# A change to a kernel

A Trainium2 kernel in Tile for eight cores. Each change is traced through the code before it is run; then its result is given, and at the end why.

## The inputs

From the reference program:

~~~python
D_MODEL = 2048
BATCH = 1
SEQ = 256
DEPTH = 1
D_CONV = 512
N_CONV_GROUPS = 4
D_ATT = 1024
N_HEADS = 8
HEAD_DIM = 128
D_CFM = 512
N_CFM_GROUPS = 4
D_MIX = D_CONV + D_ATT + D_CFM
D_IN = 3 * D_CONV + 3 * D_ATT + 2 * D_CFM
SHORT_CONV_W = 3
CFM_CONV_W = 31
MOBA_BLOCK = 256
MOBA_TOPK = 3
Q_CHUNK = 64
N_GROUPS = 4
EXPERTS_PER_GROUP = 8
N_EXPERTS = N_GROUPS * EXPERTS_PER_GROUP
TOPK_IN_GROUP = 2
D_EXPERT = 512
ROW_BLOCK = 128
EPS = 1e-6
NEG = -1e30
kernel_name = 'hymba_parallel_conv_moba_conformer_hmoe'
_drawn_inputs = setup_float32
def setup_float32(seed: int = 0) -> dict:
    key = jax.random.key(0)
    ks = jax.random.split(key, 20)
    L, D = DEPTH, D_MODEL
    def nrm(k, shape, scale):
        return jax.random.normal(k, shape, jnp.float32) * scale
    return {
        'x': nrm(ks[0], (BATCH, SEQ, D), 1.0),
        'norm1_g': 1.0 + nrm(ks[1], (L, D), 0.01),
        'w_in': nrm(ks[2], (L, D, D_IN), D ** -0.5),
        'conv_a_w': nrm(ks[3], (L, SHORT_CONV_W, D_CONV), SHORT_CONV_W ** -0.5),
        'conv_c_w': nrm(ks[4], (L, CFM_CONV_W, D_CFM), CFM_CONV_W ** -0.5),
        'conv_c_b': nrm(ks[5], (L, D_CFM), 0.01),
        'ln_c_g': 1.0 + nrm(ks[6], (L, D_CFM), 0.01),
        'ln_c_b': nrm(ks[7], (L, D_CFM), 0.01),
        'w_out': nrm(ks[8], (L, D_MIX, D), D_MIX ** -0.5),
        'norm2_g': 1.0 + nrm(ks[9], (L, D), 0.01),
        'router_g_w': nrm(ks[10], (L, D, N_GROUPS), D ** -0.5),
        'router_g_b': nrm(ks[11], (L, N_GROUPS), 0.01),
        'router_e_w': nrm(ks[12], (L, D, N_EXPERTS), D ** -0.5),
        'router_e_b': nrm(ks[13], (L, N_EXPERTS), 0.01),
        'w_gate': nrm(ks[14], (L, N_EXPERTS, D, D_EXPERT), D ** -0.5),
        'w_up': nrm(ks[15], (L, N_EXPERTS, D, D_EXPERT), D ** -0.5),
        'w_down': nrm(ks[16], (L, N_EXPERTS, D_EXPERT, D), D_EXPERT ** -0.5),
        'final_g': 1.0 + nrm(ks[17], (D,), 0.01),
    }
def setup_float32(seed=0):
    import zlib
    import numpy as np
    out = dict(_drawn_inputs(seed))
    spreads = {}
    factors = {'norm1_g': 2.909,
     'conv_c_b': 3.441,
     'ln_c_g': 14.004,
     'ln_c_b': 49.054,
     'norm2_g': 3.218,
     'router_g_b': 8.883,
     'router_e_b': 19.693,
     'final_g': 180.779}
    for name, (base, spread) in spreads.items():
        noise = np.random.default_rng([zlib.crc32(name.encode()), seed]).standard_normal(out[name].shape)
        drawn = base * np.exp(spread * noise) if base else spread * noise
        out[name] = __import__('jax').numpy.asarray(drawn.astype(out[name].dtype))
    for name, factor in factors.items():
        out[name] = (out[name] * factor).astype(out[name].dtype)
    return out
def setup_inputs():
    return {k: jnp.asarray(v).astype(jnp.bfloat16) for k, v in setup_float32(0).items()}
~~~

## The kernel

This version passes the check below. Parts that the changes do not touch are left out, as marked.

~~~python
import ml_dtypes
import numpy as np
import concourse.bass as bass
from concourse import mybir
from concourse.libnrt import PhysicalAddress, get_dma_mask_from_physical, logical_to_physical_core_id
BF = mybir.dt.bfloat16
F16 = mybir.dt.float16
F32 = mybir.dt.float32
ALU = mybir.AluOpType
ACTF = mybir.ActivationFunctionType
AX = mybir.AxisListType
AXES = ("core_a", "core_b", "hbm")
EPS = 1e-6
C = 64
C0 = 64
NE = 4
NB = 3
def input_shard_spec():
    return {
        "conv_a_w": (None, None, AXES),
        "conv_c_w": (None, None, AXES),
        "conv_c_b": (None, AXES),
# ... lines 23 to 30 left out
    }
def _core_of_rank(arm, rank):
    phys = logical_to_physical_core_id(arm.logical - arm.logical % 8 + rank, arm.node_id_4)
    return PhysicalAddress.from_phys(phys), get_dma_mask_from_physical(arm.pa.phys, phys)
def _consts(nc):
    p = np.arange(128)
    ident = (p[:, None] == p[None, :]).astype(np.float32)
# ... lines 38 to 43 left out
    first = np.where(iota <= C0, iota, -1000.0)
# ... lines 45 to 63 left out
def kernel(tc, ins, outs):
# ... lines 65 to 69 left out
    def load(out_ap, in_ap, depth=5):
        i = sy.dma_start(out=out_ap, in_=in_ap)
        if len(stream) >= depth:
            tc.add_manual_dep(
                i.ins,
                stream[-depth].ins.name,
                mybir.DependencyInfo(mybir.DependencyClass.Sync, mybir.DependencyReason.DATA),
                reason="stream depth",
            )
        stream.append(i)
# ... lines 80 to 82 left out
    ):
        st_lg = cst.tile([128, 2, 37], F32, name="lg")
        xn_all = cst.tile([128, 2, 8, 256], BF, name="xn_all")
        identb = cst.tile([128, 128], BF, name="identb")
        tabb = cst.tile([128, 128 + 64 + 2 * C], BF, name="tabb")
        tabf = cst.tile([128, 256], F32, name="tabf")
        own = cst.tile([128, 2, 32], BF, name="own")
        slope = cst.tile([128, 1], F32, name="slope")
        gT2 = cst.tile([128, 16], F32, name="gT2")
        rbias = cst.tile([128, 36], BF, name="rbias")
        tri, sel, iota, iota_all = tabb[:, 0:128], tabb[:, 128:192], tabb[:, 192 : 192 + C], tabb[:, 192 + C : 192 + 2 * C]
        identf, grpf = tabf[:, 0:128], tabf[:, 128:256]
        gf = cst.tile([128, 512], BF, name="gf")
        onesb = cst.tile([128, 128], BF, name="onesb")
        onesf = cst.tile([128, 128], F32, name="onesf")
        act.dma_start(out=identb[:], in_=tab_i[:])
        x_sb = wp.tile([128, 2, 2048], BF, name="x_sb", tag="Xg0")
# ... lines 100 to 105 left out
        epst = cst.tile([128, 1], F32, name="epst")
        act.preload_act_table_set("natural_log_exp_and_others")
        pool_e.memset(epst[:], EPS)
        pool_e.memset(onesb[:], 1.0)
        def rsqrt(dst, src, scale, part=slice(0, 128)):
            act.activation(dst, src, ACTF.Ln, bias=epst[part], scale=scale)
            act.activation(dst, dst, ACTF.Exp, scale=-0.5)
        pool_e.memset(onesf[:], 1.0)
        def load_expert(e, slot):
# ... lines 115 to 118 left out
            for q in range(4):
                g = wp.tile([128, 4, 2, 512], BF, name="wgu", tag=f"{slot}g{q}")
# ... lines 121 to 125 left out
            for q in range(4):
                d = wp.tile([128, 4, 512], BF, name="wd", tag=f"{slot}d{q}")
# ... lines 128 to 134 left out
        with tc.sbuf_pool(name="pa", bufs=1) as pa, tc.psum_pool(name="psd", bufs=1) as pd, tc.psum_pool(name="psa", bufs=7) as psp:
            def bank():
                return psp.tile([128, 512], F32, name="bk", tag="bk")
            def bankb():
                return psp.tile([128, 1024], BF, name="bkb", tag="bk")
            ln_src = pa.tile([1, 512], F32, name="ln_src")
            ln_dst = pa.tile([8, 512], F32, name="ln_dst")
            ac_src = pa.tile([128, 2, 256], BF, name="ac_src")
            ac_dst = pa.tile([128, 8, 2, 256], BF, name="ac_dst")
            yb_src = pa.tile([128, 256], F16, name="yb_src")
            yb_dst = pa.tile([128, 8, 256], F16, name="yb_dst")
            st_src = pa.tile([128, 2, 37], F32, name="st_src")
            st_dst = pa.tile([128, 8, 2, 37], F32, name="st_dst")
            xn_src = pa.tile([128, 2, 256], BF, name="xn_src")
# ... lines 149 to 155 left out
            gv = pa.tile([16, 128], BF, name="gv")
            act.dma_start(out=gv[:], in_=ins["norm1_g"][0].rearrange("(k p) -> k p", p=128))
            win = ins["w_in"][0].rearrange("(k p) c -> p k c", p=128)
            w12 = wp.tile([128, 16, 256], BF, name="w12", tag="Xg3")
            wq = wp.tile([128, 16, 128], BF, name="wq", tag="Xd0")
            wk = wp.tile([128, 16, 128], BF, name="wk", tag="Xd1")
            wv = wp.tile([128, 16, 128], BF, name="wv", tag="Xd2")
            wb = wp.tile([128, 16, 64], BF, name="wb", tag="Xd3")
# ... lines 164 to 183 left out
            cw = pa.tile([31, 128], BF, name="cw")
# ... lines 185 to 187 left out
            cvec = pa.tile([128, 3], BF, name="cvec")
# ... lines 189 to 191 left out
            rw = pa.tile([128, 2, 36], BF, name="rw")
# ... lines 193 to 196 left out
            g2l = pa.tile([128, 18], BF, name="g2l")
# ... lines 198 to 202 left out
            gT = pa.tile([128, 16], F32, name="gT")
            cwT = pa.tile([128, 31], F32, name="cwT")
            cvf = pa.tile([128, 5], F32, name="cvf")
            R = pa.tile([128, 256], F32, name="R")
            hi = wp.tile([128, 16, 256], BF, name="hi", tag="Xg1")
            lo = wp.tile([128, 16, 256], BF, name="lo", tag="Xg2")
            scr = wp.tile([128, 2048], BF, name="scr", tag="Bd3")
            scr2 = wp.tile([128, 2048], BF, name="scr2", tag="Bd2")
            bias = pa.tile([128, 2, 256], F32, name="bias")
            g2f = pa.tile([128, 2], F32, name="g2f")
            rwg = pa.tile([128, 2, 36], F32, name="rwg")
            xl = pa.tile([128, 2, 256], BF, name="xl")
            xl_flat = xl[:].rearrange("p a b -> p (a b)")
            wac = pa.tile([128, 8, 256], BF, name="wac")
            wyb = pa.tile([128, 8, 256], BF, name="wyb")
# ... lines 218 to 223 left out
            def fpa(name, w=256):
                return pa.tile([128, w], F32, name=name)
            ms = tc.manual_schedule(engines={mybir.EngineType.PE, mybir.EngineType.Activation, mybir.EngineType.DVE, mybir.EngineType.Pool})
            ms.__enter__()
            cbuf = wp.tile([128, 4, 256], F32, name="cbuf", tag="Bd1")
            zbuf = wp.tile([128, 1024], F32, name="zbuf", tag="Bd0")
            zp, dr = zbuf[:, 0:286], zbuf[:, 512:768]
            pT = pa.tile([128, 2, 256], F32, name="pT")
# ... lines 232 to 244 left out
            dps = pd.tile([128, 512], F32, name="dps")
            def warm(n):
                for _ in range(n):
                    pe.matmul(dps[:, 0:128], onesb[:], onesb[:], start=True, stop=True)
            def warm512(n):
                for _ in range(n):
                    pe.matmul(dps[:], onesb[:], xl_flat, start=True, stop=True)
# ... lines 252 to 255 left out
            p1 = bank()
            def xpose(k):
                xt = bankb()
                for c in range(2):
                    pe.transpose(xt[:, c * 128 : c * 128 + 128], x_sb[:, c, 128 * k : 128 * k + 128], identb[:])
                act.activation(hi[:, k], xt[:, 0:256], ACTF.Copy, scale=gT[:, k : k + 1])
                dve.scalar_tensor_tensor(lo[:, k], xt[:, 0:256], gT[:, k : k + 1], hi[:, k], ALU.mult, ALU.subtract)
            def pstep(ps, w, k, mcols=128):
                pe.matmul(ps[0:mcols, 0:256], w[:, k], hi[:, k], start=(k == 0), stop=False)
                pe.matmul(ps[0:mcols, 0:256], w[:, k], lo[:, k], start=False, stop=(k == 15))
            LAG = 12
# ... lines 267 to 271 left out
            ss = pa.tile([128, 2], F32, name="ss")
            rstd = pa.tile([128, 2], F32, name="rstd")
            rstdq = pa.tile([128, 2], F32, name="rstdq")
# ... lines 275 to 294 left out
            dve.tensor_tensor(t2[:], p2[:, 0:256], R[:], ALU.mult)
            hp = slice(64, 128)
            act.preload_act_table_set("sigmoid_and_others")
            act.activation(t2[hp], t2[hp], ACTF.Sigmoid)
            act.preload_act_table_set("natural_log_exp_and_others")
            dve.tensor_tensor(zp[:, 30:286], t1[:], t2[:], ALU.mult)
            pq = bank()
            for k in range(16):
                pstep(pq, wq, k)
            pk = bank()
            for k in range(16):
                pstep(pk, wk, k)
            qT, kT = fpa("qT"), fpa("kT")
            v = pa.tile([128, 2, 128], F32, name="v")
            sc = [bank(), bank()]
            def value(c):
                pv = bank()
                for k in range(16):
                    pe.matmul(pv[:, 0:128], hi[:, k, 128 * c : 128 * c + 128], wv[:, k], start=(k == 0), stop=False)
                    pe.matmul(pv[:, 0:128], lo[:, k, 128 * c : 128 * c + 128], wv[:, k], start=False, stop=(k == 15))
                return pv
            zz = fpa("zz", 512)
            cv = zz[:, 0:256]
            cv2, cv3 = cbuf[:, 0], cbuf[:, 1]
            sm = pa.tile([128, 2, 256], F32, name="sm")
            mx = pa.tile([128, 2, 3], F32, name="mx")
            ND = 21
            act.activation(cv3, zp[:, 0:256], ACTF.Copy, scale=cwT[:, 0:1])
            for j in range(1, 31 - ND):
                pr = cbuf[:, 2 + j % 2]
                act.activation(pr, zp[:, j : j + 256], ACTF.Copy, scale=cwT[:, j : j + 1])
                pool_e.tensor_tensor(cv3, cv3, pr, ALU.add)
                if j == 3:
                    act.copy(qT[:], pq[:, 0:256])
            dve.tensor_scalar(cv, zp[:, 30:286], cwT[:, 30:31], cvf[:, 0:1], ALU.mult, ALU.add)
            dve.tensor_scalar(cv2, zp[:, 29:285], cwT[:, 29:30], None, ALU.mult)
            for i, j in enumerate(range(28, 30 - ND, -1)):
                o = cv2 if i % 2 else cv
                dve.scalar_tensor_tensor(o, zp[:, j : j + 256], cwT[:, j : j + 1], o, ALU.mult, ALU.add)
                if i == 12:
                    dve.tensor_tensor(kT[:], pk[:, 0:256], R[:], ALU.mult)
            dve.tensor_tensor(cv, cv, cv2, ALU.add)
            dve.tensor_tensor(cv, cv, cv3, ALU.add)
            act.activation(zz[hp, 256:512], cv[hp], ACTF.Square)
            eB = load_expert(1, "B")
            pv = [value(0)]
            for c in range(2):
                wdt = 128 * (c + 1)
                pe.matmul(sc[c][:, 0:wdt], qT[:, 128 * c : 128 * c + 128], kT[:, 0:wdt], start=True, stop=True)
            pv.append(value(1))
            lps = bank()
            pe.matmul(lps[0:1, :], onesf[hp, 0:1], zz[hp, :], start=True, stop=True)
            act.copy(ln_src[:], lps[0:1, :])
            n = cc.remote_dma_broadcast_einops(ln_dst[:], ln_src[:], remote_sem=s_ln, repeat="R p f -> S (R p) f")
            cc.wait_inc(s_ln, n, acquire=[ln_dst[:]])
            for c in range(2):
                wdt = 128 * (c + 1)
                s = sm[:, c, 0:wdt]
                dve.scalar_tensor_tensor(s, sc[c][:, 0:wdt], rstdq[:, c : c + 1], bias[:, c, 0:wdt], ALU.mult, ALU.add)
                dve.tensor_reduce(mx[:, c, 0:1], s, AX.X, ALU.max, negate=True)
                act.activation(s, s, ACTF.Exp, bias=mx[:, c, 0:1], accum_out=mx[:, c, 1:2])
            for c in range(2):
                act.activation(v[:, c], pv[c][:, 0:128], ACTF.Copy, scale=rstd[:, c : c + 1])
            for c in range(2):
# ... lines 359 to 361 left out
                dve.tensor_scalar(s, s, mx[:, c, 2:3], None, ALU.mult)
            p3 = bank()
            def bstep(k):
                pe.matmul(p3[0:64, 0:256], wb[:, k], hi[:, k], start=(k == 0), stop=(k == 15))
                pe.matmul(p3[64:128, 0:256], wb[:, k], lo[:, k], start=(k == 0), stop=(k == 15))
            for k in range(14):
                bstep(k)
            for c in range(2):
                for b in range(c + 1):
                    tp = bank()
                    pe.transpose(tp[:, 0:128], sm[:, c, 128 * b : 128 * b + 128], identf)
                    act.copy(pT[:, b, 128 * c : 128 * c + 128], tp[:, 0:128])
            for k in range(14, 16):
                bstep(k)
            xps = [bank(), bank()]
            for m in range(2):
                for c in range(2):
                    pe.matmul(xps[m][:, 128 * c : 128 * c + 128], xl[:, c, 128 * m : 128 * m + 128], identb[:], start=(c == 0), stop=False, skip_group_check=True)
            lsum = bank()
            pe.matmul(lsum[:], onesf[0:8, :], ln_dst[:], start=True, stop=True)
            yps = bank()
            pe.matmul(yps[:, 0:256], v[:, 0], pT[:, 0], start=True, stop=False)
            pe.matmul(yps[:, 0:256], v[:, 1], pT[:, 1], start=False, stop=True)
            bg, yac = t1, t2
            lo64 = slice(0, 64)
            lw = fpa("lw", 512)
            var, zc = lw[hp, 0:256], lw[hp, 256:512]
# ... lines 389 to 399 left out
            dve.tensor_tensor(zc, zc, var, ALU.mult)
            dve.tensor_tensor(bg[lo64], bg[lo64], p3[lo64, 0:256], ALU.add)
            dve.tensor_tensor(bg[lo64], bg[lo64], R[lo64], ALU.mult)
            dve.tensor_tensor(yac[lo64], bg[lo64], cv[lo64], ALU.mult)
# ... lines 404 to 414 left out
            xnT = pa.tile([128, 2, 256], F32, name="xnT")
            for m in range(2):
                for r in range(8):
                    pe.matmul(xps[m][:, 0:256], wyb[:, r, 128 * m : 128 * m + 128], yb_dst[:, r], start=False, stop=False, skip_group_check=True)
            warm512(22)
            for m in range(2):
                for r in range(8):
                    for hl in range(2):
                        pe.matmul(xps[m][:, 0:256], wac[:, r, 128 * m : 128 * m + 128], ac_dst[:, r, hl], start=False, stop=(r == 7 and hl == 1), skip_group_check=True)
                if m == 0:
                    act.copy(xnT[:, m], xps[m][:, 0:256])
                else:
                    dve.tensor_copy(xnT[:, m, 0:128], xps[m][:, 0:128])
                    act.copy(xnT[:, m, 128:256], xps[m][:, 128:256])
            xp = [bank(), bank()]
            for c in range(2):
                rp = bank()
                for m in range(2):
                    pe.matmul(rp[:, 0:36], xnT[:, m, 128 * c : 128 * c + 128], rwg[:, m], start=(m == 0), stop=(m == 1))
                dve.tensor_copy(st_src[:, c, 0:36], rp[:, 0:36])
                for m in range(2):
                    pe.transpose(xp[c][:, 128 * m : 128 * m + 128], xnT[:, m, 128 * c : 128 * c + 128], identf)
                act.activation(sm[:, c], xp[c][:, 0:256], ACTF.Square, accum_out=st_src[:, c, 36:37])
                dve.tensor_copy(xn_src[:, c], xp[c][:, 0:256])
            n = cc.remote_dma_broadcast_einops(st_dst[:], st_src[:], remote_sem=s_st, repeat="R p c f -> S p R c f")
            cc.wait_inc(s_st, n, acquire=[st_dst[:]])
            n = cc.remote_dma_broadcast_einops(xn_all[:], xn_src[:], remote_sem=s_xn, repeat="R p c f -> S p c R f")
            cc.wait_inc(s_xn, n, acquire=[xn_all[:]])
            warm512(28)
            dve.tensor_reduce(st_lg[:], st_dst[:].rearrange("p r c f -> p c f r"), AX.X, ALU.add)
            ms.__exit__(None, None, None)
            cc_ctx.__exit__(None, None, None)
        with (
            tc.sbuf_pool(name="pb", bufs=1) as pb,
            tc.psum_pool(name="psf", bufs=1) as psf,
            tc.psum_pool(name="psb", bufs=6) as psp,
        ):
            def bank():
                return psp.tile([128, 512], F32, name="bk", tag="bk")
            def bankb():
                return psp.tile([128, 1024], BF, name="bkb", tag="bk")
            eX = load_expert(2, "X")
            eC = load_expert(3, "A")
            experts = [eA, eB, eX, eC]
            lg = st_lg
            rstd2 = cst.tile([128, 2], F32, name="rstd2")
            rsqrt(rstd2[:], lg[:, :, 36], 1.0 / 2048)
            for c in range(2):
                dve.scalar_tensor_tensor(lg[:, c, 0:36], lg[:, c, 0:36], rstd2[:, c : c + 1], rbias[:], ALU.mult, ALU.add)
            gm = cst.tile([128, 2, 1], F32, name="gm")
            dve.tensor_reduce(gm[:], lg[:, :, 0:4], AX.X, ALU.max)
            eg = cst.tile([128, 2, 4], F32, name="eg")
            dve.tensor_tensor(eg[:], lg[:, :, 0:4], gm[:].to_broadcast([128, 2, 4]), ALU.subtract)
            pen = cst.tile([128, 2, 4], F32, name="pen")
            dve.tensor_scalar(pen[:], eg[:], 0.0, -1e30, ALU.is_lt, ALU.mult)
            act.activation(eg[:], eg[:], ACTF.Exp)
            le = cst.tile([128, 2, 32], F32, name="le")
            mx8 = cst.tile([128, 2, 8], F32, name="mx8")
            for c in range(2):
                dve.tensor_tensor(
                    le[:, c].rearrange("p (g e) -> p g e", g=4),
                    lg[:, c, 4:36].rearrange("p (g e) -> p g e", g=4),
                    pen[:, c, :, None].to_broadcast([128, 4, 8]),
                    ALU.add,
                )
                dve.max(mx8[:, c], le[:, c])
            lel = cst.tile([128, 2, NE], F32, name="lel")
            dve.tensor_copy(lel[:], le[:, :, bass.ds(pid_dve * NE, NE)])
            m1 = cst.tile([128, 2, NE], F32, name="m1")
            m2 = cst.tile([128, 2, NE], F32, name="m2")
            A = cst.tile([128, 2, NE], F32, name="A")
            Ab = cst.tile([128, 2, NE], BF, name="Ab")
            G = cst.tile([128, 2, NE], F32, name="G")
# ... lines 488 to 490 left out
            dve.tensor_tensor(m2[:], m2[:], m1[:], ALU.is_gt)
            dve.tensor_tensor(Ab[:], m1[:], m2[:], ALU.add)
            dve.tensor_tensor(A[:], m1[:], m2[:], ALU.add)
            pp = bank()
            pe.matmul(pp[:, 0:NE], tri, Ab[:, 0], start=True, stop=True)
            pe.matmul(pp[:, NE : 2 * NE], onesb[:], Ab[:, 0], start=True, stop=False)
            pe.matmul(pp[:, NE : 2 * NE], tri, Ab[:, 1], start=False, stop=True)
            pos = cst.tile([128, 2, NE], F32, name="pos")
            dve.scalar_tensor_tensor(
                pos[:].rearrange("p c e -> p (c e)"), pp[:, 0 : 2 * NE], 1.0, A[:].rearrange("p c e -> p (c e)"), ALU.add, ALU.mult
            )
            P = pb.tile([128, 2, NE, C], BF, name="P")
            GPd = pb.tile([128, 2, 3, 2, C], BF, name="GPd")
            for c in range(2):
                for e in range(NE):
                    (pool_e if c and e > 1 else dve).tensor_scalar(P[:, c, e], iota, pos[:, c, e : e + 1], rstd2[:, c : c + 1], ALU.is_equal, ALU.mult)
            pg = cst.tile([128, 2, 1], F32, name="pg")
            dve.tensor_reduce(pg[:], eg[:], AX.X, ALU.add)
            e2 = cst.tile([128, 2, 1], F32, name="e2")
            dve.tensor_tensor(e2[:], mx8[:, :, 1:2], mx8[:, :, 0:1], ALU.subtract)
            act.activation(e2[:], e2[:], ACTF.Exp)
            gg = cst.tile([128, 2, 2], F32, name="gg")
            dve.scalar_tensor_tensor(gg[:, :, 0:1], e2[:], 1.0, pg[:], ALU.add, ALU.mult)
            dve.reciprocal(gg[:, :, 0:1], gg[:, :, 0:1])
            dve.tensor_tensor(gg[:, :, 1:2], gg[:, :, 0:1], e2[:], ALU.mult)
            dve.tensor_tensor(m1[:], m1[:], gg[:, :, 0:1].to_broadcast(bc), ALU.mult)
            dve.tensor_tensor(m2[:], m2[:], gg[:, :, 1:2].to_broadcast(bc), ALU.mult)
            dve.tensor_tensor(G[:], m1[:], m2[:], ALU.add)
            pe.matmul(pp[:, 2 * NE : 3 * NE], onesb[:], Ab[:, 0], start=True, stop=False)
            pe.matmul(pp[:, 2 * NE : 3 * NE], onesb[:], Ab[:, 1], start=False, stop=True)
            cmax = cst.tile([128, 1], F32, name="cmax")
            cint = cst.tile([128, 1], mybir.dt.int32, name="cint")
            pos_x = cst.tile([128, 2, NB, NE], F32, name="pos_x")
            g_x = cst.tile([128, 2, NB, NE], F32, name="g_x")
            dve.tensor_reduce(cmax[:], pp[:, 2 * NE : 3 * NE], AX.X, ALU.max)
            dve.tensor_copy(cint[:], cmax[:])
            for b in range(NB):
                pool_e.tensor_scalar(pos_x[:, :, b], pos[:], -float(C0 + C * b), None, ALU.add)
                pool_e.tensor_copy(g_x[:, :, b], G[:])
            h2T = pb.tile([128, 16, NE, C], BF, name="h2T")
            xnf = xn_all[:].rearrange("p c r f -> p c (r f)")
            for k in range(16):
                hp_ = bank()
                for c in range(2):
                    pe.matmul(hp_[:, 0 : NE * C], xnf[:, c, bass.DynSlice(k, 128, step=16)], P[:, c].rearrange("p e s -> p (e s)"), start=(c == 0), stop=(c == 1))
                dst = h2T[:, k].rearrange("p e s -> p (e s)")
                if k % 2:
                    act.activation(dst, hp_[:, 0 : NE * C], ACTF.Copy, scale=gT2[:, k : k + 1])
                else:
                    dve.tensor_scalar(dst, hp_[:, 0 : NE * C], gT2[:, k : k + 1], None, ALU.mult)
            for c in range(2):
# ... lines 542 to 545 left out
            gpt = pb.tile([128, 3, 256], BF, name="gpt")
            gps2 = bankb()
            for e in range(3):
                for c in range(2):
                    pe.transpose(gps2[:, e * 256 + c * 128 : e * 256 + c * 128 + 128], GPd[:, c, e].rearrange("p u s -> p (u s)"), identb[:])
            act.copy(gpt[:].rearrange("p e t -> p (e t)"), gps2[:, 0:768])
            y01 = pb.tile([128, 4, 512], BF, name="y01")
            y_sb = pb.tile([128, 2, 4, 256], BF, name="y_sb")
            fin = psf.tile([128, 512], F32, name="fin")
            fin2 = psf.tile([128, 512], F32, name="fin2")
            for j in range(4):
                js = slice(32 * j, 32 * j + 32)
                for t, lo_, hi_ in ((fin, 0, 256 if j == 3 else 512), (fin2, 256, 512 if j == 3 else 256)):
                    for c in range(2):
                        if lo_ < hi_:
                            pe.matmul(
# ... lines 562 to 566 left out
                                tile_position=(0, 32 * j),
                                skip_group_check=True,
                            )
            def activate(gu, tag="hT0"):
                sg = pb.tile([128, 256], F32, name="sg")
                sl = act.activation(sg[:], gu[:, 0:256], ACTF.Silu)
                hb = pb.tile([128, 256], BF, name="hb")
                dve.tensor_tensor(hb[:], sg[:], gu[:, 256:512], ALU.mult)
                ht = bankb()
                for fi in range(2):
                    pe.transpose(ht[:, 128 * fi : 128 * fi + 128], hb[:, 128 * fi : 128 * fi + 128], identb[:])
                hT = pb.tile([128, 2, 2, C], BF, name="hT", tag=tag)
                dve.tensor_copy(hT[:].rearrange("p a b s -> p (a b s)"), ht[:, 0:256])
                return hT, sl
            def gu_step(gu, lhs, rhs, k):
                for h in range(2):
                    pe.matmul(gu[64 * h : 64 * h + 64, :], lhs, rhs[:, :, 256 * h : 256 * h + 256], start=(k == 0), stop=(k == 15))
            def gate_up_mm(e, gu=None, ks=range(16)):
                wgt, _ = experts[e]
                gu = gu or bank()
                for k in ks:
                    gu_step(gu, h2T[:, k, e], wgt[k // 4][:, k % 4], k)
                return gu
            def down(w, hT, dst, i):
                yp = bank()
                for f in range(4):
                    h, fi = f // 2, f % 2
                    for dh in range(2):
                        pe.matmul(yp[64 * dh : 64 * dh + 64, 0:256], hT[:, fi, h], w[:, f, 256 * dh : 256 * dh + 256], start=(f == 0), stop=(f == 3))
                if i % 2:
                    act.copy(dst, yp[:, 0:256])
                else:
                    dve.tensor_copy(dst, yp[:, 0:256])
            gus = [gate_up_mm(0), gate_up_mm(1)]
            gu2 = gate_up_mm(2, ks=range(0, 8))
            hTs = [activate(gus[0])[0], activate(gus[1], "hT1")[0]]
            for q in range(4):
                yp = bank()
                for f in range(4):
                    h, fi = f // 2, f % 2
                    for e in range(2):
                        pe.matmul(yp[64 * e : 64 * e + 64, :], hTs[e][:, fi, h], experts[e][1][q][:, f], start=(f == 0), stop=(f == 3))
                if q % 2:
                    act.copy(y01[:, q], yp[:])
                else:
                    dve.tensor_copy(y01[:, q], yp[:])
            gate_up_mm(2, gu2, range(8, 16))
            hT2, _ = activate(gu2, "hT1")
            extra = wp.tile([128, 2, 2048], BF, name="extra", tag="Bg3")
            pool_e.memset(extra[:], 0.0)
            load_max = nc.values_load(cint[0:1, 0:1], min_val=0, max_val=256, skip_runtime_bounds_check_because="a count of 256 tokens")
            with tc.If(load_max > C0, preferred_fallthrough_block=False):
                with tc.For_i(0, NB, 1) as b, tc.For_i(0, NE, 1) as e:
                    i = b * NE + e
                    sel_x = pb.tile([128, 2, 2], F32, name="sel_x")
                    dve.tensor_copy(sel_x[:, :, 0:1], pos_x[:].rearrange("p c b e -> p c (b e)")[:, :, bass.ds(i, 1)])
                    dve.tensor_copy(sel_x[:, :, 1:2], g_x[:].rearrange("p c b e -> p c (b e)")[:, :, bass.ds(i, 1)])
                    px = pb.tile([128, 2, C], BF, name="px")
                    gx = pb.tile([128, 2, 2, C], BF, name="gx")
                    for c in range(2):
                        dve.tensor_scalar(px[:, c], iota_all, sel_x[:, c, 0:1], rstd2[:, c : c + 1], ALU.is_equal, ALU.mult)
                        dve.tensor_scalar(
                            gx[:, c], iota_all[:, None, :].to_broadcast([128, 2, C]), sel_x[:, c, 0:1], sel_x[:, c, 1:2], ALU.is_equal, ALU.mult
                        )
                    gxt = pb.tile([128, 256], BF, name="gxt")
                    gxp = bankb()
# ... lines 633 to 635 left out
                    hx = pb.tile([128, 16, C], BF, name="hx")
                    for k in range(16):
                        hp_ = bank()
                        for c in range(2):
                            pe.matmul(hp_[:, 0:C], xnf[:, c, bass.DynSlice(k, 128, step=16)], px[:, c], start=(c == 0), stop=(c == 1))
# ... lines 641 to 643 left out
                    ds_ = ins["w_down"][0, bass.ds(e, 1)].rearrange("o (k p) f -> p (o k) f", p=128)
                    gu = bank()
                    for k2 in range(8):
                        wx = wp.tile([128, 2, 2, 512], BF, name="wx", tag=f"Bd{k2 % 2}")
                        pool_e.dma_start(out=wx[:, :, 0, :], in_=gs[:, 2 * k2 : 2 * k2 + 2])
                        pool_e.dma_start(out=wx[:, :, 1, :], in_=us[:, 2 * k2 : 2 * k2 + 2])
                        for kk in range(2):
                            gu_step(gu, hx[:, 2 * k2 + kk], wx[:, kk], 2 * k2 + kk)
                    hT, _ = activate(gu)
                    yx = pb.tile([128, 4, 256], BF, name="yx")
                    for q in range(4):
                        dx = wp.tile([128, 4, 512], BF, name="dx", tag=f"Bd{2 + q % 2}")
                        pool_e.dma_start(out=dx[:], in_=ds_[:, :, 512 * q : 512 * q + 512])
                        down(dx, hT, yx[:, q], q)
                        xb = [bank(), bank()]
                        for c in range(2):
                            for dh in range(2):
                                hs = slice(64 * dh, 64 * dh + 64)
                                pe.matmul(
                                    xb[dh][:, 256 * c : 256 * c + 256],
                                    gxt[hs, 128 * c : 128 * c + 128],
                                    yx[hs, q],
                                    start=(c == 0),
                                    stop=True,
                                    skip_group_check=True,
                                )
                        for dh in range(2):
                            o = extra[:, :, 512 * q + 256 * dh : 512 * q + 256 * dh + 256]
                            dve.tensor_tensor(o, xb[dh][:].rearrange("p (c f) -> p c f", c=2), o, ALU.add)
            rs_dst = wp.tile([128, 4, 2, 512], BF, name="rs_dst", tag="Bg0")
            rs_src = wp.tile([128, 4, 2, 512], BF, name="rs_src", tag="Bg1")
            fall = wp.tile([128, 8, 512], BF, name="fall", tag="Bg2")
            fo = pb.tile([128, 512], BF, name="fo")
            pool_e.memset(fall[:], 0.0)
            def scatter01(banks, q):
                for c in range(2):
                    for dh in range(2):
                        pe.matmul(
                            banks[dh][:, 256 * c : 256 * c + 256],
                            gpt[:, 0, 128 * c : 128 * c + 128],
                            y01[:, q, 256 * dh : 256 * dh + 256],
                            start=(c == 0),
                            stop=True,
                            skip_group_check=True,
                        )
            def scatter(banks, e, q, off, w, first):
                for c in range(2):
                    for dh in range(2):
                        hs = slice(64 * dh, 64 * dh + 64)
                        pe.matmul(
                            banks[dh][:, w * c : w * c + w],
                            gpt[hs, e - 1, 128 * c : 128 * c + 128],
                            y_sb[hs, e - 2, q, off : off + w],
                            start=(first[dh] and c == 0),
                            stop=True,
                            skip_group_check=True,
                        )
            accs = [[bank(), bank()], [bank(), bank()]]
            for q in range(2):
                scatter01(accs[q], q)
            for q in range(4):
                if q >= 2:
                    accs.append([bank(), bank()])
                    scatter01(accs[q], q)
                down(experts[2][1][q], hT2, y_sb[:, 0, q], 1)
                scatter(accs[q], 2, q, 0, 256, (False, False))
                for dh in range(2):
                    o = extra[:, :, 512 * q + 256 * dh : 512 * q + 256 * dh + 256]
                    dve.tensor_tensor(o, accs[q][dh][:].rearrange("p (c f) -> p c f", c=2), o, ALU.add)
            with tc.collective(
                replica_groups=[list(range(8))],
                shared_outs=[rs_dst[:], fall[:]],
                sems=6,
            ) as cc:
                f1 = pb.tile([128, 1], F32, name="f1")
                f2 = pb.tile([128, 1], F32, name="f2")
                gu = gate_up_mm(3)
                fs = pb.tile([128, 512], BF, name="fs")
                fs2 = pb.tile([128, 256], BF, name="fs2")
                fg = pb.tile([128, 512], F32, name="fg")
                pieces = [(q, 0, 512) for q in range(3)] + [(3, 0, 256), (3, 256, 256)]
                def start3(i):
                    q, off, wid = pieces[i]
                    w = wid // 2
                    col = 512 * q + off
                    acc = [bank(), bank()]
                    if i >= 3:
                        pe.matmul(acc[0][:, 0 : 2 * w], identb[:], extra[:, :, col : col + w], start=True, stop=True, skip_group_check=True)
                    return acc
                def down3(i, acc):
                    q, off, wid = pieces[i]
                    w = wid // 2
                    wd = experts[3][1][q]
                    yp = bank()
                    for f in range(4):
                        h, fi = f // 2, f % 2
                        for dh in range(2):
                            pe.matmul(
                                yp[64 * dh : 64 * dh + 64, 0:w], hT[:, fi, h], wd[:, f, off + w * dh : off + w * dh + w], start=(f == 0), stop=(f == 3)
                            )
                    act.copy(y_sb[:, 1, q, off // 2 : off // 2 + w], yp[:, 0:w])
                def view(t, i):
                    q, off, wid = pieces[i]
                    return t[:, q].rearrange("p c f -> p (c f)")[:, 2 * off : 2 * off + 2 * wid].rearrange("p (c f) -> p c f", c=2)
                def fold(i):
                    j, off, wid = pieces[i]
                    js = slice(32 * j, 32 * j + 32)
                    dst = view(rs_dst, i)
                    for c in range(2):
                        pe.matmul(
                            (fin2 if off else fin)[js, off : off + wid],
                            sel[:, 32 * c : 32 * c + 32],
                            dst[:, c],
                            start=False,
                            stop=True,
                            tile_position=(0, 32 * j),
                            skip_group_check=True,
                        )
                accs = [start3(0), start3(1)]
                hT, sl = activate(gu)
                ld = act.preload_act_table_set("natural_log_exp_and_others")
                tc.add_manual_dep(
                    ld.ins, sl.ins.name, mybir.DependencyInfo(mybir.DependencyClass.NoSync, mybir.DependencyReason.DATA), reason="table order"
                )
                down3(0, accs[0])
                for i, (q, off, wid) in enumerate(pieces):
                    w = wid // 2
                    col = 512 * q + off
                    acc = accs[i]
                    if i >= 1 and i < 4:
                        accs.append(start3(i + 1))
                    if i < 4:
                        down3(i + 1, accs[i + 1])
                    scatter(acc, 3, q, off // 2, w, (i < 3, True))
                    src, dst = view(rs_src, i), view(rs_dst, i)
                    for dh in range(2):
                        o, a = src[:, :, w * dh : w * dh + w], acc[dh][:, 0 : 2 * w].rearrange("p (c f) -> p c f", c=2)
                        if dh == 0 and i >= 3:
                            act.copy(o, a)
                        else:
                            dve.tensor_tensor(o, a, extra[:, :, col + w * dh : col + w * dh + w], ALU.add)
                    n = cc.remote_dma_broadcast_einops(
                        dst, src, remote_sem=cc.sems[i], rearrange="R (S a) c f -> S (R a) c f", sizes={"a": 16}
                    )
                    cc.wait_inc(cc.sems[i], n, acquire=[dst])
                for i in range(4):
                    fold(i)
                act.activation(fs[0:96], fin[0:96], ACTF.Square, accum_out=f1[0:96])
                act.activation(fs[96:128, 0:256], fin[96:128, 0:256], ACTF.Square, accum_out=f1[96:128])
                dve.tensor_tensor(fg[0:96], fin[0:96], gf[0:96], ALU.mult)
                dve.tensor_tensor(fg[96:128, 0:256], fin[96:128, 0:256], gf[96:128, 0:256], ALU.mult)
                fb = bank()
                fold(4)
                pe.matmul(fb[:, 0:1], grpf, f1[:], start=True, stop=False)
                act.activation(fs2[96:128], fin2[96:128, 256:512], ACTF.Square, accum_out=f2[96:128])
                dve.tensor_tensor(fg[96:128, 256:512], fin2[96:128, 256:512], gf[96:128, 256:512], ALU.mult)
                pe.matmul(fb[:, 0:1], grpf[96:128], f2[96:128], start=False, stop=True)
                r3 = pb.tile([128, 1], F32, name="r3")
                rsqrt(r3[:], fb[:, 0:1], 1.0)
# ... lines 803 to 812 left out
                for j in range(4):
                    for c in range(2):
                        q = 32 * j + 16 * c
                        eng = sy if c else act
                        eng.dma_start(out=ov[j, c], in_=fall[q : q + 16])
~~~

## The check

Each version is built for the chip and then run in the instruction-level simulator with its race detector on. The run must end, and the outputs must be finite and agree with the reference within bounds. A version can fail by a data race, a semaphore race, a deadlock, NaN or inf, wrong values, a read of memory that it has not written, or a refusal by the build. The simulator fills memory that was never written with NaN and refuses most reads of bytes that still belong to an earlier tile. Tile gives a tile its slot at its first write; tiles of one tag take their slots in the order in which the code first writes them, while other ready work may be reordered; a deadlock over slots is found when the kernel is built. The race detector takes semaphore waits and drains, with what follows from them, as order. Queue order serves between TensorE's matmuls and transposes, except in the row-tile case below; on another engine it does not order a compute instruction's write after an earlier compute instruction's read, whatever the distance. It also counts as data races, when nothing orders them, two engines on one PSUM bank and 32-partition quadrant, reads included; two matmuls from different row tiles of one tiling mode into one bank and quadrant; and two Pool instructions in which different Q7 cores both read or both write the same 16 partitions, the cores being counted from each operand's start partition. A wait on an engine's compute instruction covers its earlier compute instructions. Most reads of SBUF or PSUM bytes last written under another tensor's name are refused, padding included.

## Change 1, to the kernel above

~~~diff
--- before.py
+++ after.py
@@ -614,6 +614,44 @@
             hT2, _ = activate(gu2, "hT1")
             extra = wp.tile([128, 2, 2048], BF, name="extra", tag="Bg3")
             pool_e.memset(extra[:], 0.0)
+            def scatter01(banks, q):
+                for c in range(2):
+                    for dh in range(2):
+                        pe.matmul(
+                            banks[dh][:, 256 * c : 256 * c + 256],
+                            gpt[:, 0, 128 * c : 128 * c + 128],
+                            y01[:, q, 256 * dh : 256 * dh + 256],
+                            start=(c == 0),
+                            stop=True,
+                            skip_group_check=True,
+                        )
+            def scatter(banks, e, q, off, w, first):
+                for c in range(2):
+                    for dh in range(2):
+                        hs = slice(64 * dh, 64 * dh + 64)
+                        pe.matmul(
+                            banks[dh][:, w * c : w * c + w],
+                            gpt[hs, e - 1, 128 * c : 128 * c + 128],
+                            y_sb[hs, e - 2, q, off : off + w],
+                            start=(first[dh] and c == 0),
+                            stop=True,
+                            skip_group_check=True,
+                        )
+            gu3 = None
+            accs = [[bank(), bank()], [bank(), bank()]]
+            for q in range(2):
+                scatter01(accs[q], q)
+            for q in range(4):
+                if q >= 2:
+                    accs.append([bank(), bank()])
+                    scatter01(accs[q], q)
+                down(experts[2][1][q], hT2, y_sb[:, 0, q], 1)
+                scatter(accs[q], 2, q, 0, 256, (False, False))
+                for dh in range(2):
+                    o = extra[:, :, 512 * q + 256 * dh : 512 * q + 256 * dh + 256]
+                    dve.tensor_tensor(o, accs[q][dh][:].rearrange("p (c f) -> p c f", c=2), o, ALU.add)
+                if q >= 1:
+                    gu3 = gate_up_mm(3, gu3, range(4 * q - 4, 4 * q))
             load_max = nc.values_load(cint[0:1, 0:1], min_val=0, max_val=256, skip_runtime_bounds_check_because="a count of 256 tokens")
             with tc.If(load_max > C0, preferred_fallthrough_block=False):
                 with tc.For_i(0, NB, 1) as b, tc.For_i(0, NE, 1) as e:
@@ -675,41 +713,6 @@
             fall = wp.tile([128, 8, 512], BF, name="fall", tag="Bg2")
             fo = pb.tile([128, 512], BF, name="fo")
             pool_e.memset(fall[:], 0.0)
-            def scatter01(banks, q):
-                for c in range(2):
-                    for dh in range(2):
-                        pe.matmul(
-                            banks[dh][:, 256 * c : 256 * c + 256],
-                            gpt[:, 0, 128 * c : 128 * c + 128],
-                            y01[:, q, 256 * dh : 256 * dh + 256],
-                            start=(c == 0),
-                            stop=True,
-                            skip_group_check=True,
-                        )
-            def scatter(banks, e, q, off, w, first):
-                for c in range(2):
-                    for dh in range(2):
-                        hs = slice(64 * dh, 64 * dh + 64)
-                        pe.matmul(
-                            banks[dh][:, w * c : w * c + w],
-                            gpt[hs, e - 1, 128 * c : 128 * c + 128],
-                            y_sb[hs, e - 2, q, off : off + w],
-                            start=(first[dh] and c == 0),
-                            stop=True,
-                            skip_group_check=True,
-                        )
-            accs = [[bank(), bank()], [bank(), bank()]]
-            for q in range(2):
-                scatter01(accs[q], q)
-            for q in range(4):
-                if q >= 2:
-                    accs.append([bank(), bank()])
-                    scatter01(accs[q], q)
-                down(experts[2][1][q], hT2, y_sb[:, 0, q], 1)
-                scatter(accs[q], 2, q, 0, 256, (False, False))
-                for dh in range(2):
-                    o = extra[:, :, 512 * q + 256 * dh : 512 * q + 256 * dh + 256]
-                    dve.tensor_tensor(o, accs[q][dh][:].rearrange("p (c f) -> p c f", c=2), o, ALU.add)
             with tc.collective(
                 replica_groups=[list(range(8))],
                 shared_outs=[rs_dst[:], fall[:]],
@@ -717,7 +720,7 @@
             ) as cc:
                 f1 = pb.tile([128, 1], F32, name="f1")
                 f2 = pb.tile([128, 1], F32, name="f2")
-                gu = gate_up_mm(3)
+                gu = gate_up_mm(3, gu3, range(12, 16))
                 fs = pb.tile([128, 512], BF, name="fs")
                 fs2 = pb.tile([128, 256], BF, name="fs2")
                 fg = pb.tile([128, 512], F32, name="fg")
@@ -727,7 +730,7 @@
                     w = wid // 2
                     col = 512 * q + off
                     acc = [bank(), bank()]
-                    if i >= 3:
+                    if i >= 1:
                         pe.matmul(acc[0][:, 0 : 2 * w], identb[:], extra[:, :, col : col + w], start=True, stop=True, skip_group_check=True)
                     return acc
                 def down3(i, acc):
@@ -774,11 +777,11 @@
                         accs.append(start3(i + 1))
                     if i < 4:
                         down3(i + 1, accs[i + 1])
-                    scatter(acc, 3, q, off // 2, w, (i < 3, True))
+                    scatter(acc, 3, q, off // 2, w, (i < 1, True))
                     src, dst = view(rs_src, i), view(rs_dst, i)
                     for dh in range(2):
                         o, a = src[:, :, w * dh : w * dh + w], acc[dh][:, 0 : 2 * w].rearrange("p (c f) -> p c f", c=2)
-                        if dh == 0 and i >= 3:
+                        if dh == 0 and i >= 1:
                             act.copy(o, a)
                         else:
                             dve.tensor_tensor(o, a, extra[:, :, col + w * dh : col + w * dh + w], ALU.add)
~~~

### Trace

1. Hunks in order.
 - Hunk 1: `scatter01`, `scatter` and the q loop move ahead of `values_load` and `tc.If`. They touch `bk` banks, `y_sb[:, 0, q]`, `extra`, `y01`, `gpt` and `hT2`. A new `gu3` (one `bk` bank) receives gate/up steps of expert 3 for q = 1, 2, 3.
 - Hunk 2: the old copies of that code, placed after the `fall` memset, go.
 - Hunk 3: `gate_up_mm(3)` becomes `gate_up_mm(3, gu3, range(12, 16))`.
 - Hunk 4: `start3` seeds `acc[0]` from `extra` for i >= 1 instead of i >= 3.
 - Hunk 5: the start flag becomes `i < 1`, and `act.copy` serves dh = 0 for i >= 1.

2. Are the moved operands written by then? `gpt` is filled by `act.copy(gpt...)`, `y01` by the four-q loop, `hT2` by `activate(gu2, "hT1")`, `extra` by `pool_e.memset(extra[:], 0.0)`; all stand above in the code. `scatter(accs[q], 2, ...)` reads `y_sb[hs, 0, q, 0:256]`, which `down(..., y_sb[:, 0, q], 1)` writes just before. Every read has its writer under the same name.

3. Does moving the adds before the `If` alter the sum? `extra` starts at 0, the q loop does `o = acc + o`, and the loops in the `If` also do `o = xb + o`. Nothing overwrites `extra` after its memset, so only the order of bf16 roundings changes. The tile dependencies cover memset, add and later reads.

4. k coverage of `gu3`: q = 1 gives range(0, 4), q = 2 range(4, 8), q = 3 range(8, 12), then 12 to 15 in the collective. `start=(k == 0)` occurs once per half and `stop` at k = 15. `gu = gu or bank()` opens a bank only for None. Halves h = 0 and 1 occupy different quadrants, so their clears do not meet.

5. Can something clear the open group while the `If` runs? The Trainium skill's PSUM page says a first matmul clears bits over its own 2 KiB bank and written quadrants. `gu3` stays live until `activate(gu)`, so its bank is not handed out; banks used inside the `If` are others. `fin` and `fin2` are likewise open across this block.

6. Slots, 6 in `bk`. First writes: accs[0] (2), accs[1] (2), yp0 makes 5, yp1 makes 6. `gu3` at q = 1 takes a slot freed by yp0's copy or by accs[0]'s adds, neither of which needs `gu3`. At q = 2: gu3, yp and accs[2] give 4, plus at most accs[1]'s 2, which the q = 1 adds free. q = 3 repeats this.
 Inside the `If`, 5 remain: `gu` 1, `yp` 1, `xb` 2, or `hp_` alone; enough.

7. Slots in the collective. `gu3` is held, start3(1) writes accs[1][0], and `ht` makes 3. At i = 0, yp1 and accs[0]'s pair come: accs[1][0], yp1 and two more, 4 plus a passing yp0. At i = 1: accs[1] 2, accs[2][0], yp2, plus accs[0]'s 2 until drained: 6, and draining accs[0] needs only `rs_src` and `extra`. At i = 2 and 3 the same shape holds. No cycle.

8. Do the weights of expert 3 depend on the `If`? `eC` uses "A" tags, freed by expert 0's matmuls, which precede. `load_expert` is partly left out. The printed tags show no tie to the block; `wx` and `dx` use "Bd" tags, whose expert 1 readers ended with the `y01` loop. No new wait.

9. Values for i = 1, 2: w = 256, col = 512 or 1024. The seed writes `acc[0][:, 0:512]` with `extra[:, :, col:col+256]`, two blocks of 256, matching columns `w * c`. The scatter's start is (False, True) for dh, so bank 0 accumulates and bank 1 is opened by c = 0 and overwritten at c = 1's clear columns. dh = 0 then copies, dh = 1 adds `extra` at col + 256. Each part is added once. For i = 0: (True, True), both through the DVE add.

10. Row tiles: the K = 128 seed then K = 64 scatter at rows 0 in bank 0 are of different tiling modes; bank 1 sees only rows 64 from `scatter`. No pair of row tiles of one mode shares a bank. Operands are bf16 SBUF with fp32 PSUM output, and ScalarE may read PSUM and write the bf16 `rs_src`.

11. Weighing: no fault was found. The riskiest access is the `gu3` bank held open across the `If`; it is closed by its later use in `gate_up_mm(3, gu3, range(12, 16))`, which keeps the tile live, with five banks left for the block. The forecast is a pass.

Verdict before the run: it passes the check (chance of passing: 87 in 100).

### Result

The version deadlocked.

~~~text
concourse.bass_interp.DeadlockException: Deadlock detected!
Tile bkb_1470 (needed by I-1435, BassTileConditionalBlock from kernel.py::656) is waiting for a slot of tag 'bk' of pool 'psb' (bufs=6); only 1 of that tag's slots is held (by bk_1359), but this control-flow block can't start until as many are free as its body uses.
If the tiles on a line above must be live at the same time, raise bufs= for their tag or give some of them another tag.
Core 0, ins I-1710, InstMatmult from kernel.py::734 deadlocked waiting for instruction I-1644, InstTensorTensor from kernel.py::710 to complete in instruction I-1710
Core 0, ins I-1710, InstMatmult from kernel.py::734 deadlocked waiting for instruction I-1681, InstMatmult from kernel.py::700 to start in instruction I-1710
Core 0, ins I-1712, InstActivation from kernel.py::572 deadlocked waiting for instruction I-1597, InstActivation from kernel.py::572 to start in instruction I-1712
Core 0, ins I-1714, InstTensorTensor from kernel.py::574 deadlocked waiting for instruction I-1712, InstActivation from kernel.py::572 to complete in instruction I-1714
Core 0, ins I-1714, InstTensorTensor from kernel.py::574 deadlocked waiting for instruction I-1599, InstTensorTensor from kernel.py::574 to start in instruction I-1714
Core 0, ins I-1716, InstMatmult from kernel.py::577 deadlocked waiting for instruction I-1714, InstTensorTensor from kernel.py::574 to complete in instruction I-1716
Core 0, ins I-1716, InstMatmult from kernel.py::577 deadlocked waiting for instruction I-1710, InstMatmult from kernel.py::734 to start in instruction I-1716
Core 0, ins I-1717, InstMatmult from kernel.py::577 deadlocked waiting for instruction I-1714, InstTensorTensor from kernel.py::574 to complete in instruction I-1717
Core 0, ins I-1717, InstMatmult from kernel.py::577 deadlocked waiting for instruction I-1716, InstMatmult from kernel.py::577 to start in instruction I-1717
Core 0, ins I-1717, InstMatmult from kernel.py::577 deadlocked waiting for in
~~~

## Trying a fix

The message says that the conditional block cannot start until as many `bk` slots of `psb` (bufs=6) are free as its body uses, and that `bk_1359` holds one. At the `tc.If` only the bank opened by `gu3 = gate_up_mm(3, gu3, range(4 * q - 4, 4 * q))` at q = 1 is still live: its last steps and `activate(gu)` stand after the block. Steps 5 and 6 left five slots; the body's banks `gxp`, `hp_`, `gu`, `ht`, `yp` and `xb` rotate over all six. The block waits for a reader that waits behind the block. The engine lines follow, and the last is cut. A repair can take the open accumulator out of that tag. `fin` and `fin2` already stay open in `psf`, so `gu3` joins them. PSUM has eight banks, all taken by 2 + 6, so `psb` drops to five. Closing `gu3` before the block would drop the change's split.

~~~diff
--- before.py
+++ after.py
@@ -448,5 +448,5 @@
             tc.sbuf_pool(name="pb", bufs=1) as pb,
             tc.psum_pool(name="psf", bufs=1) as psf,
-            tc.psum_pool(name="psb", bufs=6) as psp,
+            tc.psum_pool(name="psb", bufs=5) as psp,
         ):
             def bank():
@@ -638,5 +638,5 @@
                             skip_group_check=True,
                         )
-            gu3 = None
+            gu3 = psf.tile([128, 512], F32, name="gu3")
             accs = [[bank(), bank()], [bank(), bank()]]
             for q in range(2):
~~~

No `bk` tile stays live across the `If`, so all five slots can be free, and PSUM holds 3 + 5 = 8 banks. The new risk is five slots elsewhere. Before the block, accs[0], accs[1] and yp0 make exactly 5, and yp0's copy needs none. In the collective at most four are needed at once: a seeded next bank, the current pair and `yp`. The body needs `gu` or `yp` with two `xb`. The left-out lines leave a small doubt. Chance of passing: 86 in 100.

The patched version passed the check.

The run confirms that the build orders the block and that values and races hold in the simulator, with five `bk` slots and `gu3` in `psf`; the patched version was not run on a chip. The patch cures the fault for the check and keeps every hunk of the change except the line `gu3 = None`. It gives up one rotating `bk` slot throughout this section. No single hunk is proven alone.

## Why change 1 failed

The message gives the rule: a control-flow block starts only when as many slots are free as its body uses. The body opens 31 printed `bk` tiles per trip, so five of six were too few. The same block is scheduled with `bufs=5` and none held, so the need is capped by `bufs`. Before the change, `gu = gate_up_mm(3)` came wholly after the block, and no `bk` tile was held across it.

On a chip. The build stops while the instructions are being ordered, so no program exists and nothing reaches a chip.

The trace in hindsight. Step 6 went wrong: "Inside the `If`, 5 remain: `gu` 1, `yp` 1, `xb` 2, or `hp_` alone; enough." It counted the tiles live together, as for straight-line code. An `If` is scheduled as one discrete unit, so what counts is the body's whole use of the tag, up to `bufs`.

Step 5 saw `gu3` open across the block but asked only about cleared bits. Step 7's "No cycle" took the block as already started. Step 8's "No new wait" holds for the weights it examined, not for `bk`. Step 11 took the later use in `gate_up_mm(3, gu3, range(12, 16))` as what closes the risk, "with five banks left for the block"; the reads in `activate(gu)`, which wait behind the block, are what keeps the sixth slot held.

To carry over. When a change leaves a pool tile live across a Tile `If` or loop whose body uses no tile of that tag that is already live before it, compare the tag's free slots with all that the body uses of that tag, up to `bufs`, rather than with the tiles live at one moment. If fewer are free than that, look for the last use of each held tile: where uses that wait for the block keep the free slots too few, there is a cycle.
